# A change to a kernel

A Trainium2 kernel in Tile. Each change is traced through the code before it is run; then its result is given, and at the end why.

## The inputs

From the reference program:

~~~python
D_MODEL = 1024
BATCH = 1
SEQ = 1024
DEPTH = 1
CHUNK = 64
Q_BLOCK = 128
A_HEADS = 8
A_HEAD_DIM = 64
A_WIDTH = A_HEADS * A_HEAD_DIM
KV_LATENT = 128
IDX_HEADS = 8
IDX_DIM = 64
TOPK_MAX = 256
B_HEADS = 8
B_HEAD_DIM = 64
B_WIDTH = B_HEADS * B_HEAD_DIM
W_LORA = 64
A_LORA = 64
G_LORA = 128
D_FF = 4 * D_MODEL
RMS_EPS = 1e-6
GN_EPS = 64e-5
N_IN_A = A_WIDTH + KV_LATENT + IDX_HEADS * IDX_DIM + IDX_DIM + IDX_HEADS
N_IN_B = 3 * B_WIDTH + W_LORA + A_LORA + G_LORA
N_IN = N_IN_A + N_IN_B
MIX_WIDTH = A_WIDTH + B_WIDTH
kernel_name = 'hybrid_dsa_rwkv7_adaln_block'
_first_inputs = setup_inputs
~~~

The reference program's inputs, by name, type and shape:

~~~text
x: float32 [1, 1024, 1024]
c: float32 [1, 1024]
w_ada: float32 [1, 1024, 6144]
b_ada: float32 [1, 6144]
g_mix: float32 [1, 1024]
g_ffn: float32 [1, 1024]
w_in: float32 [1, 1024, 3016]
g_q: float32 [1, 64]
g_k: float32 [1, 64]
g_kv: float32 [1, 128]
w_uk: float32 [1, 128, 8, 64]
w_uv: float32 [1, 128, 8, 64]
mu_shift: float32 [1, 1792]
w0: float32 [1, 512]
w2: float32 [1, 64, 512]
a0: float32 [1, 512]
a2: float32 [1, 64, 512]
g2: float32 [1, 128, 512]
k_k: float32 [1, 512]
k_a: float32 [1, 512]
r_k: float32 [1, 8, 64]
ln_w: float32 [1, 512]
ln_b: float32 [1, 512]
w_out: float32 [1, 1024, 1024]
w_ff1: float32 [1, 1024, 4096]
w_ff2: float32 [1, 4096, 1024]
~~~

## The kernel

This version passes the check below. Parts that the changes do not touch are left out, as marked.

~~~python
import concourse.bass as bass
import concourse.tile as tile
from concourse import mybir
F32 = mybir.dt.float32
F32R = mybir.dt.float32r
BF16 = mybir.dt.bfloat16
I32 = mybir.dt.int32
AF = mybir.ActivationFunctionType
ALU = mybir.AluOpType
AX = mybir.AxisListType
PSUM = bass.MemoryType.PSUM
S = 1024
D = 1024
HALF = 512
FF = 4096
TOPK = 256
NEG = -1.0e30
EM05 = 0.6065306597126334
RMS_EPS = 1e-6
GN_EPS = 64e-5
LB = 1
XB = 1
OFF_B = 1224
C_Q, C_LAT, C_QI, C_KI = 0, 512, 640, 1152
PC = {}
# ... lines 26 to 30 left out
NPC = _n
CC = {}
_n = 0
for _name, _w in (("ident", 128), ("oblk", 128), ("tri", 128), ("zmask", 128), ("yinit", 256), ("ind", 32), ("sel", 128),
                  ("dmat", 128), ("cdiag", 128)):
    CC[_name] = (_n, _w)
    _n += _w
NCC = _n
def make_consts():
    import numpy as np
    c = np.zeros((128, NCC), np.float32)
    def put(name, a):
        o, w = CC[name]
        c[:, o:o + w] = a
    p = np.arange(128)
    put("ident", np.eye(128))
    put("oblk", (p[:, None] // 64 == p[None, :] // 64))
    same = p[:, None] // 64 == p[None, :] // 64
# ... lines 49 to 71 left out
MARKS, MK = [], [None]
def body(tc, I, out, dbg=None):
    nc = tc.nc
    V, G, A, T = nc.vector, nc.gpsimd, nc.scalar, nc.tensor
    from contextlib import ExitStack
    ctx = ExitStack()
    def mmul(out, lhsT, rhs, start=True, stop=True, **kw):
        r = T.matmul(out, lhsT, rhs, start=start, stop=stop, **kw)
        if MK[0]:
            MARKS.append((MK[0], int(r.ins.name.split("-")[1])))
            MK[0] = None
        return r
    def mark(n):
        MK[0] = n
    cst = ctx.enter_context(tc.tile_pool(name="cst", bufs=1))
    per = ctx.enter_context(tc.tile_pool(name="per", bufs=1))
    wp = ctx.enter_context(tc.tile_pool(name="wp", bufs=2))
    hp = ctx.enter_context(tc.tile_pool(name="hp", bufs=1))
    dp_cm = tc.tile_pool(name="dp", bufs=1)
    dp = dp_cm.__enter__()
    pm = ctx.enter_context(tc.tile_pool(name="pm", bufs=1, space=PSUM))
    BANKS = dict(mm=2, dx=1, f=2, c=2, o=1)
    def pst(tag):
        return pm.tile([128, 512], F32, name="ps_" + tag, tag=tag, bufs=BANKS[tag])
    con = cst.tile([128, NCC], F32, name="con")
    prm = cst.tile([128, NPC], F32, name="prm")
    nc.sync.dma_start(prm, I["prm"])
    nc.sync.dma_start(con, I["con"])
    def C(name, a=0, b=None):
        o, w = CC[name]
        return con[:, o + a:o + (w if b is None else b)]
    def P(name, a=0, b=None):
        o, w = PC[name]
        return prm[:, o + a:o + (w if b is None else b)]
    ident = C("ident")
    ones128 = cst.tile([128, 128], F32, name="ones128")
    V.memset(ones128, 1.0)
    epsr = cst.tile([128, 1], F32, name="epsr")
    V.memset(epsr, RMS_EPS)
    epsg = cst.tile([128, 1], F32, name="epsg")
    V.memset(epsg, GN_EPS)
    dmat = cst.tile([128, 128], BF16, name="dmat")
    V.tensor_copy(dmat, C("dmat"))
    nsl = cst.tile([128, 8, 128], BF16, name="nsl")
    for h in range(8):
        G.tensor_scalar(nsl[:, h, :], ident, -2.0 * 2.0 ** -(h + 1), 1.0, ALU.mult, ALU.mult)
    omu = cst.tile([128, 14], F32, name="omu")
    V.tensor_scalar(omu, P("mu"), -1.0, 1.0, ALU.mult, ALU.add)
    oka = cst.tile([128, 4], F32, name="oka")
    V.tensor_scalar(oka, P("k_a"), -1.0, 1.0, ALU.mult, ALU.add)
    gqk = cst.tile([128, 1], F32, name="gqk")
    V.tensor_tensor(gqk, P("g_q"), P("g_k"), ALU.mult)
    V.tensor_scalar(gqk, gqk, 0.125, None, ALU.mult)
    w2a = cst.tile([65, 512], F32, name="w2a")
    nc.sync.dma_start(w2a[0:64], I["w2"])
    nc.sync.dma_start(w2a[64:65], I["w0"])
    a2w = cst.tile([128, 512], F32, name="a2w")
    nc.sync.dma_start(a2w[64:128], I["a2"])
    g2w = cst.tile([128, 512], F32, name="g2w")
    nc.sync.dma_start(g2w, I["g2"])
    mod = per.tile([128, 48], F32, name="mod")
    lastp = per.tile([128, 2, 14], F32, name="lastp")
    V.memset(lastp[:, 0, :], 0.0)
    Hst = [per.tile([128, 2, 64], F32, name=f"H{j}") for j in range(4)]
    for j in range(4):
        V.memset(Hst[j], 0.0)
    wn = [per.tile([128, 4, 8], F32, name=f"wn{i}") for i in range(2)]
    mixd = tc.dram_tile([8, 128, S], F32, name="mixd")
    khd = tc.dram_tile([4, 128, S], F32, name="khd")
    qhd = tc.dram_tile([2, 4, 128, HALF], F32, name="qhd")
    rkvd = tc.dram_tile([12, 128, S], F32, name="rkvd")
    xwd = tc.dram_tile([128, S], F32, name="xwd")
    sgd = tc.dram_tile([128, S], F32, name="sgd")
    rnd = tc.dram_tile([8, S], F32, name="rnd")
    ssd = tc.dram_tile([8, S], F32, name="ssd")
    qid = tc.dram_tile([4, 128, S], F32, name="qid")
    kid = tc.dram_tile([64, S], F32, name="kid")
    vd = tc.dram_tile([S, 512], F32, name="vd")
    csil = cst.tile([128, 8, 32], F32, name="csil")
    V.memset(csil, 0.0)
    A.activation(csil[:, :, 0], P("c"), AF.Silu)
    g1 = per.tile([128, 16], F32, name="g1")
    def modulation(j, rp, bufs):
        mark('mod')
        pc = pst("dx")
        for nb in range(8):
            raw = rp.tile([128, 8, 128], F32, name="wraw", tag="wraw", bufs=bufs)
            col = j * 1024 + nb * 128
            nc.sync.dma_start(raw, I["w_ada"][:, col:col + 128].rearrange("(k p) n -> p k n", p=128))
            ps = pst("mm")
            for k in range(8):
                g = k % 4
                mmul(ps[32 * g:32 * g + 32, 0:128], csil[:, k, :], raw[:, k, :], start=(k < 4), stop=(k >= 4),
                     tile_position=(0, 32 * g))
            row = wp.tile([128, 128], F32, name="mrow", tag="mrow", bufs=2)
            A.copy(row, ps[:, 0:128])
            mmul(pc[:, nb:nb + 1], row, ones128[:, 0:1])
        V.tensor_tensor(mod[:, 8 * j:8 * j + 8], pc[:, 0:8], P("b_ada", 8 * j, 8 * j + 8), ALU.add)
    def mod_scale(n):
        sc = mod[:, 8:16] if n == 0 else mod[:, 32:40]
        gg = P("g_mix") if n == 0 else P("g_ffn")
        V.scalar_tensor_tensor(g1[:, 8 * n:8 * n + 8], sc, 1.0, gg, ALU.add, ALU.mult)
    def h_tiles(hp=hp):
        hh = hp.tile([128, 8, HALF], F32R, name="hh", tag="hh", bufs=1)
        hl = hp.tile([128, 8, HALF], F32R, name="hl", tag="hl", bufs=1)
        return hh, hl
    def norm_in(hf, xp, nb, tag):
        mark('norm%d' % hf)
        hh, hl = h_tiles()
        for tt in range(4):
            xin = xp.tile([128, D], F32, name="xin", tag="xin", bufs=nb)
            nc.sync.dma_start(xin, I["x"][hf * HALF + tt * 128:hf * HALF + tt * 128 + 128, :])
            jk = dp.tile([128, D], BF16, name="njk", tag="shy", bufs=2)
            ss = dp.tile([128, 2], F32, name="nss", tag="nss", bufs=2)
            A.activation(jk, xin, AF.Square, accum_out=ss[:, 0:1])
            A.activation(ss[:, 1:2], ss[:, 0:1], AF.Sqrt, scale=1.0 / D, bias=epsr)
            V.reciprocal(ss[:, 1:2], ss[:, 1:2])
            V.tensor_scalar(xin, xin, ss[:, 1:2], None, ALU.mult)
            for kk in range(2):
                ps = pst(tag)
                for k in range(4):
                    T.transpose(ps[:, k * 128:(k + 1) * 128], xin[:, (kk * 4 + k) * 128:(kk * 4 + k + 1) * 128], ident)
                v = xp.tile([128, 4, 128], F32, name="nv", tag="nv", bufs=nb)
                for k in range(4):
                    kx = kk * 4 + k
                    V.tensor_scalar(v[:, k, :], ps[:, k * 128:k * 128 + 128], g1[:, kx:kx + 1], mod[:, kx:kx + 1],
                                    ALU.mult, ALU.add)
                dst = (slice(None), slice(kk * 4, kk * 4 + 4), slice(tt * 128, tt * 128 + 128))
                A.copy(hh[dst], v)
                G.tensor_tensor(hl[dst], v, hh[dst].bitcast(F32), ALU.subtract)
        return hh, hl
    def load_xT(hf, xp):
        xT = xp.tile([128, 8, HALF], F32, name="xT", tag="xT", bufs=1)
        for tt in range(4):
            xin = xp.tile([128, D], F32, name="xin2", tag="xin2", bufs=XB)
            nc.sync.dma_start(xin, I["x"][hf * HALF + tt * 128:hf * HALF + tt * 128 + 128, :])
            for kk in range(2):
                ps = pst("dx")
                for k in range(4):
                    T.transpose(ps[:, k * 128:(k + 1) * 128], xin[:, (kk * 4 + k) * 128:(kk * 4 + k + 1) * 128], ident)
                A.copy(xT[:, kk * 4:kk * 4 + 4, tt * 128:tt * 128 + 128], ps.rearrange("p (k t) -> p k t", k=4))
        return xT
    def norm_T(xT, n, xp, hp):
        ps = pst("dx")
        for k in range(8):
            sq = xp.tile([128, HALF], F32, name="sq", tag="s2", bufs=3)
            A.activation(sq, xT[:, k, :], AF.Square)
            g = k % 4
            mmul(ps[32 * g:32 * g + 32, :], ones128[:, 0:32], sq, start=(k < 4), stop=(k >= 4),
                 tile_position=(0, 32 * g))
        part = xp.tile([128, HALF], F32, name="part", tag="s2", bufs=3)
        A.copy(part, ps)
        ps2 = pst("dx")
        mmul(ps2, C("sel"), part)
        rn = xp.tile([128, HALF], F32, name="rn", tag="rn", bufs=1)
        A.activation(rn, ps2, AF.Sqrt, scale=1.0 / D, bias=epsr)
        V.reciprocal(rn, rn)
        hh, hl = h_tiles(hp)
        for k in range(8):
            v = xp.tile([128, HALF], F32, name="hv", tag="s2", bufs=3)
            V.tensor_tensor(v, xT[:, k, :], rn, ALU.mult)
            V.tensor_scalar(v, v, g1[:, 8 * n + k:8 * n + k + 1], mod[:, 24 * n + k:24 * n + k + 1], ALU.mult, ALU.add)
            A.copy(hh[:, k, :], v)
            V.tensor_tensor(hl[:, k, :], v, hh[:, k, :].bitcast(F32), ALU.subtract)
        return hh, hl
    def load_w(w, row0, nk, col0, M):
        raw = wp.tile([128, 8, 128], F32, name="wraw", tag="wraw", bufs=2)
        nc.sync.dma_start(raw[:, 0:nk, 0:M],
                          w[row0:row0 + nk * 128, col0:col0 + M].rearrange("(k p) n -> p k n", p=128))
        hi = wp.tile([128, 8, 128], F32R, name="whi", tag="whi", bufs=2)
        lo = wp.tile([128, 8, 128], F32R, name="wlo", tag="wlo", bufs=2)
        A.copy(hi[:, 0:nk, 0:M], raw[:, 0:nk, 0:M])
        G.tensor_tensor(lo[:, 0:nk, 0:M], raw[:, 0:nk, 0:M], hi[:, 0:nk, 0:M].bitcast(F32), ALU.subtract)
        return hi, lo
    def dense(w, row0, nk, col0, M, rh, rl):
        hi, lo = load_w(w, row0, nk, col0, M)
        ps = pst("mm")
        for k in range(nk):
            mmul(ps[0:M], hi[:, k, 0:M], rh(k), start=(k == 0), stop=False)
            mmul(ps[0:M], hi[:, k, 0:M], rl(k), start=False, stop=False)
            mmul(ps[0:M], lo[:, k, 0:M], rh(k), start=False, stop=(k == nk - 1))
        return ps
    def proj(hf, hT, col0, M):
        return dense(I["w_in"], 0, 8, col0, M, lambda k: hT[0][:, k, :], lambda k: hT[1][:, k, :])
    def shifted(hf, hT, mi, col0, dst=None):
        ps = proj(hf, hT, OFF_B + col0, 128)
        t1 = dp.tile([128, HALF], F32, name="sh1", tag="sh1", bufs=2)
        A.activation(t1, ps, AF.Identity, scale=omu[:, mi:mi + 1])
        y = dst if dst is not None else dp.tile([128, HALF], F32, name="shy", tag="shy", bufs=2)
        mu = P("mu", mi, mi + 1)
        V.scalar_tensor_tensor(y[:, 1:HALF], ps[:, 0:HALF - 1], mu, t1[:, 1:HALF], ALU.mult, ALU.add)
        V.scalar_tensor_tensor(y[:, 0:1], lastp[:, hf, mi:mi + 1], mu, t1[:, 0:1], ALU.mult, ALU.add)
        if hf == 0:
            A.copy(lastp[:, 1, mi:mi + 1], ps[:, HALF - 1:HALF])
        return y
    def stat(ps, src, j):
        mmul(ps[0:8, :], C("ind", 8 * j, 8 * j + 8), src, start=(j == 0), stop=(j == 3))
    def inverse(ps, sl, floor, scale, bias):
        st = dp.tile([8, HALF], F32, name="stt", tag="fsq", bufs=2)
        A.copy(st, ps[0:8, :])
        nc.sync.dma_start(ssd[:, sl], st)
        r = dp.tile([128, 32], F32, name="sti", tag="sti", bufs=2)
        nc.sync.dma_start(r, ssd[:, sl].rearrange("r (q n) -> r q n", n=32))
        A.activation(r, r, AF.Sqrt, scale=scale, bias=bias)
        if floor:
            V.tensor_scalar(r, r, floor, None, ALU.max)
        V.reciprocal(r, r)
        nc.sync.dma_start(rnd[:, sl].rearrange("r (q n) -> r q n", n=32), r)
    def spread(dst, j, sl):
        for h in range(2):
            nc.sync.dma_start(dst[h * 64:h * 64 + 64], rnd[2 * j + h:2 * j + h + 1, sl].to_broadcast([64, HALF]))
    def rwkv_proj(hf, hT):
        mark('bproj%d' % hf)
        sl = slice(hf * HALF, hf * HALF + HALF)
        pss = pst("dx")
        for i, nm in ((1, "k"), (0, "r"), (2, "v")):
            if i == 0:
                y = shifted(hf, hT, 0, 1536)
                A.activation(y[0:64], y[0:64], AF.Tanh)
                nc.sync.dma_start(xwd[:, sl], y)
                y = shifted(hf, hT, 1, 1664)
                A.activation(y, y, AF.Sigmoid)
                nc.sync.dma_start(sgd[:, sl], y)
            for j in range(4):
                y = shifted(hf, hT, 2 + i * 4 + j, i * 512 + j * 128)
                nc.sync.dma_start(rkvd[i * 4 + j, :, sl], y)
                if i == 1:
                    sq = dp.tile([128, HALF], F32, name="fsq", tag="fsq", bufs=2)
                    A.activation(sq, y, AF.Square, scale=P("k_k", j, j + 1))
                    stat(pss, sq, j)
            if i == 1:
                inverse(pss, sl, 1e-12, 1.0, 0.0)
    def c3(x):
        return x.rearrange("p (c t) -> p c t", t=64)
    def flat(x):
        return x.rearrange("p a b -> p (a b)")
    def rwkv_feat(hf, j, L4, bd, gp, rp):
        mark('feat%d%d' % (hf, j))
        tw, xa, sg = L4
        sl = slice(hf * HALF, hf * HALF + HALF)
        def tmp(nm, tag=None, bufs=1):
            return rp.tile([128, HALF], F32, name=nm, tag=tag or nm, bufs=bufs)
        rT, kT = tmp("rT"), tmp("kT")
        v2 = rp.tile([128, 8, 2, 64], F32, name="v2", tag="v2", bufs=1)
        nc.sync.dma_start(kT, rkvd[4 + j, :, sl])
        nc.sync.dma_start(rT, rkvd[j, :, sl])
        for d in range(2):
            nc.sync.dma_start(v2[:, :, d, :], c3(rkvd[8 + j, :, sl]))
        KR, Lb = (gp.tile([128, 8, 2, 64], F32, name=n, tag=n, bufs=2) for n in ("KR", "Lb"))
        WC = gp.tile([128, 8], F32, name="WC", tag="WC", bufs=2)
        bvs = gp.tile([128, HALF], F32, name="bvs", tag="bvs", bufs=3)
        sig = rp.tile([128, 4, 128], F32, name="sig", tag="sig", bufs=1)
        ps = pst("f")
        for tt in range(4):
            mmul(ps[:, tt * 128:tt * 128 + 128], tw[:, tt * 128:tt * 128 + 128], w2a[:, j * 128:j * 128 + 128])
        A.activation(sig, ps.rearrange("p (a b) -> p a b", a=4), AF.Sigmoid)
        prn = tmp("prn")
        spread(prn, j, sl)
        kap = tmp("kap")
        V.scalar_tensor_tensor(kap, kT, P("k_k", j, j + 1), prn, ALU.mult, ALU.mult)
        pa = pst("f")
        mmul(pa, a2w[64:128, j * 128:j * 128 + 128], xa[64:128, :])
        aT = tmp("aT")
        A.activation(aT, pa, AF.Sigmoid, bias=P("a0", j, j + 1))
        kp = tmp("kp")
        A.activation(kp, aT, AF.Identity, scale=P("k_a", j, j + 1), bias=oka[:, j:j + 1])
        G.tensor_tensor(kp, kp, kT, ALU.mult)
        bT = aT
        G.tensor_tensor(bT, kap, aT, ALU.mult)
        rk = tmp("rk", "Bh")
        V.scalar_tensor_tensor(rk, rT, P("r_k", j, j + 1), kp, ALU.mult, ALU.mult)
        pb = pst("f")
        mmul(pb, C("oblk"), rk)
        V.tensor_tensor(c3(bvs), c3(pb), v2[:, :, 0, :], ALU.mult)
        pw = pst("f")
        for tt in range(4):
            mmul(pw[:, tt * 128:tt * 128 + 128], sig[:, tt, :], C("tri"))
        wi, wr = tmp("wincl"), tmp("wrec", bufs=2)
        A.activation(wi, pw, AF.Exp, scale=-EM05)
        A.activation(wr, pw, AF.Exp, scale=EM05)
        wi3 = c3(wi)
        V.tensor_copy(WC, wi3[:, :, 63])
        V.tensor_tensor(KR[:, :, 0, 1:64], c3(kap)[:, :, 1:64], wi3[:, :, 0:63], ALU.mult)
        V.tensor_copy(KR[:, :, 0, 0], c3(kap)[:, :, 0])
        G.tensor_tensor(KR[:, :, 1, :], c3(rT), wi3, ALU.mult)
        Bh, Kh = tmp("Bh"), wr
        V.tensor_tensor(Bh, bT, wr, ALU.mult)
        G.tensor_tensor(Kh, kp, wr, ALU.mult)
        gram(Bh, KR, Lb, "f")
        BKs = rp.tile([128, 8, 2, 64], F32, name="BKs", tag="BKs", bufs=1)
        wcb = WC.unsqueeze(2).to_broadcast([128, 8, 64])
        G.tensor_tensor(BKs[:, :, 0, :], c3(Bh), wcb, ALU.mult)
        G.tensor_tensor(BKs[:, :, 1, :], c3(Kh), wcb, ALU.mult)
        return dict(KR=KR, Lb=Lb, WC=WC, bvs=bvs, Kh=Kh, BKs=BKs, v2=v2, **{n: t[j % len(t)] for n, t in bd.items()})
    def gram(src, KR, dst, tag):
        for u in (0, 4):
            pz = pst(tag)
            for c in range(4):
                cc = u + c
                for h in range(2):
                    r = slice(h * 64, h * 64 + 64)
                    mmul(pz[r, c * 128:c * 128 + 128], src[r, cc * 64:cc * 64 + 64], flat(KR[r, cc, :, :]),
                         tile_position=(h * 64, h * 64))
            V.tensor_tensor(dst[:, u:u + 4, :, :].rearrange("p a b c -> p a (b c)"),
                            pz.rearrange("p (a b) -> p a b", a=4),
                            C("zmask").unsqueeze(1).to_broadcast([128, 4, 128]), ALU.mult)
    def rwkv_feat2(hf, j, R, gp):
        R["Mt"] = Mt = gp.tile([128, 8, 2, 64], F32, name="Mt", tag="Mt", bufs=1)
        R["BKn"] = BKn = gp.tile([128, 8, 128], F32, name="BKn", tag="BKn", bufs=1)
        R["UV"] = UV = gp.tile([128, 8, 128], F32, name="UV", tag="UV", bufs=1)
# ... lines 382 to 396 left out
    def rwkv_inv(hf, j, R, rp):
        mark('inv%d%d' % (hf, j))
        Lb, TT = R["Lb"], R["TT"]
        Ld = rp.tile([128, 8, 32], F32, name="Ld", tag="Ld", bufs=1)
# ... lines 401 to 404 left out
        Lu = rp.tile([128, 32, 32], F32, name="Lu", tag="Lu", bufs=1)
        V.transpose(Lu, Ld.rearrange("p u t -> p t u").unsqueeze(2).to_broadcast([128, 32, 4, 8]))
        Y = rp.tile([128, 32, 8], F32, name="Y", tag="Y", bufs=1)
        V.tensor_copy(Y.rearrange("p a b -> p (a b)"), C("yinit"))
        tmp = rp.tile([128, 128], F32, name="ytmp", tag="ytmp", bufs=1)
# ... lines 410 to 421 left out
        AT = rp.tile([128, 8, 32], F32, name="AT", tag="AT", bufs=1)
# ... lines 423 to 426 left out
        Gs = rp.tile([128, 8, 32], F32, name="Gs", tag="Gs", bufs=1)
# ... lines 428 to 444 left out
    def rwkv_chain(hf, j, R, rp):
# ... lines 446 to 448 left out
        On = rp.tile([128, 4, 2, 64], F32, name="On", tag="On", bufs=2)
        for c in range(8):
# ... lines 451 to 458 left out
            for h in range(2):
                A.copy(Ub[h * 64:h * 64 + 64, h, :], pu[0:64, h * 64:h * 64 + 64])
            mmul(ph[:, 0:128], BKn[:, c, :], UV[:, c, :])
            mmul(px[64:128, 0:128], Lb[:, c, 1, :], flat(Ub), start=False, stop=True, tile_position=(0, 64),
# ... lines 463 to 467 left out
            p = (c % 2) * 64
            A.copy(On[p:p + 64, c // 2, :, :].rearrange("p b c -> p (b c)"), px[64:128, 0:128])
        return On
    def rwkv_out(hf, j, R, On, sg, rp):
        mark('rout%d%d' % (hf, j))
        O16 = On.rearrange("p a c d -> p (a c) d")
        st = rp.tile([128, 2, 8], F32, name="gst", tag="gst", bufs=2)
        V.tensor_reduce(st[:, 0, :], O16, AX.X, ALU.add)
        V.tensor_scalar(st[:, 0, :], st[:, 0, :], 1.0 / 64, None, ALU.mult)
        V.tensor_tensor(O16, O16, st[:, 0, :].unsqueeze(2).to_broadcast([128, 8, 64]), ALU.subtract)
        sq = rp.tile([128, 8, 64], F32, name="gsq", tag="gsq", bufs=1)
        A.activation(sq, O16, AF.Square)
        V.tensor_reduce(st[:, 1, :], sq, AX.X, ALU.add)
        A.activation(st[:, 1, :], st[:, 1, :], AF.Sqrt, scale=1.0 / 64, bias=epsg)
        V.reciprocal(st[:, 1, :], st[:, 1, :])
        G.tensor_tensor(O16, O16, st[:, 1, :].unsqueeze(2).to_broadcast([128, 8, 64]), ALU.mult)
        pn = pst("c")
        for cp in range(4):
            T.transpose(pn[:, cp * 128:cp * 128 + 128], On[:, cp, :, :].rearrange("p a b -> p (a b)"), ident)
        ob = rp.tile([128, HALF], F32, name="ob", tag="gsq", bufs=1)
        A.activation(ob, pn, AF.Identity, scale=P("ln_w", j, j + 1), bias=P("ln_b", j, j + 1))
        G.tensor_tensor(ob, ob, R["bvs"], ALU.add)
        pg = pst("c")
# ... lines 491 to 493 left out
    def attn_proj(hf, hT):
        mark('aproj%d' % hf)
        t0 = hf * HALF
        sl = slice(t0, t0 + HALF)
        def t2(nm, tag, bufs=2):
            return dp.tile([128, HALF], F32, name=nm, tag=tag, bufs=bufs)
        def stats(x, j, pss):
            s2 = t2("asq", "fsq")
            A.activation(s2, x, AF.Square)
            stat(pss, s2, j)
        def rescale(pss, gcol, dst):
            inverse(pss, sl, None, 1.0 / 64, epsr)
            for j in range(4):
                y = t2("ary", "shy")
                nc.sync.dma_start(y, dst(j))
                pb = t2("arb", "sh1")
                spread(pb, j, sl)
                if gcol is None:
                    V.tensor_tensor(y, y, pb, ALU.mult)
                else:
                    V.scalar_tensor_tensor(y, y, gcol, pb, ALU.mult, ALU.mult)
                nc.sync.dma_start(dst(j), y)
        ps = proj(hf, hT, C_KI, 72)
        kx = t2("kx", "shy")
        A.copy(kx[0:72], ps[0:72])
        nc.sync.dma_start(kid[:, sl], kx[0:64])
        pw = pst("dx")
        for tt in range(4):
            T.transpose(pw[:, tt * 128:tt * 128 + 72], kx[0:72, tt * 128:tt * 128 + 128], ident[0:72, 0:72])
        A.mul(wn[hf], pw.rearrange("p (a b) -> p a b", a=4)[:, :, 64:72], 512.0 ** -0.5)
        for j in range(4):
            ps = proj(hf, hT, C_QI + j * 128, 128)
            qr = t2("qir", "shy")
            A.copy(qr, ps)
            nc.sync.dma_start(qid[j, :, sl], qr)
        ps = proj(hf, hT, C_LAT, 128)
        craw = t2("craw", "shy")
        A.copy(craw, ps)
        sq = t2("asq", "fsq")
        A.activation(sq, ps, AF.Square)
        pc = pst("dx")
        mmul(pc, ones128, sq)
        rn = t2("arn", "arn", 1)
        A.activation(rn, pc, AF.Sqrt, scale=1.0 / 128, bias=epsr)
        V.reciprocal(rn, rn)
        cT = t2("cT", "cT", 1)
        V.scalar_tensor_tensor(cT, craw, P("g_kv"), rn, ALU.mult, ALU.mult)
        wkv = wp.tile([128, 2, 512], F32, name="wkv", tag="wraw", bufs=2)
        nc.sync.dma_start(wkv[:, 0, :], I["w_uk"])
        nc.sync.dma_start(wkv[:, 1, :], I["w_uv"])
        pss = pst("dx")
        for j in range(4):
            pk = pst("mm")
            mmul(pk, wkv[:, 0, j * 128:j * 128 + 128], cT)
            kr = t2("kr0", "shy")
            A.copy(kr, pk)
            stats(kr, j, pss)
            nc.sync.dma_start(khd[j, :, sl], kr)
        for tt in range(4):
            pv = pst("mm")
            mmul(pv, cT[:, tt * 128:tt * 128 + 128], wkv[:, 1, :])
            vs = t2("vs", "sh1")
            A.copy(vs, pv)
            nc.sync.dma_start(vd[t0 + tt * 128:t0 + tt * 128 + 128, :], vs)
        rescale(pss, None, lambda j: khd[j, :, sl])
        pss = pst("dx")
        for j in range(4):
            ps = proj(hf, hT, C_Q + j * 128, 128)
            qr = t2("qr0", "shy")
            A.copy(qr, ps)
            stats(qr, j, pss)
            nc.sync.dma_start(qhd[hf, j], qr)
        rescale(pss, gqk, lambda j: qhd[hf, j])
    def indexer(hf, ap, mp):
        mark('idx%d' % hf)
        def width(b):
            return (4 * hf + b + 1) * 128
        masks = []
        for b in range(4):
            mk = mp.tile([128, width(b)], BF16, name=f"mk{b}", tag=f"mk{b}", bufs=1)
            masks.append(mk)
        blocks = [b for b in range(4) if 4 * hf + b >= 2]
        for b in range(4):
            if b not in blocks:
                W = width(b)
# ... lines 579 to 583 left out
        SW = (hf + 1) * HALF
        kir = ap.tile([128, S], F32, name="kir", tag="kir", bufs=1)
        for r in (0, 64):
            nc.sync.dma_start(kir[r:r + 64, 0:SW], kid[:, 0:SW])
        kiH = ap.tile([128, S], F32R, name="kiH", tag="kiH", bufs=1)
        kiL = ap.tile([64, S], F32R, name="kiL", tag="kiL", bufs=1)
        A.copy(kiH[:, 0:SW], kir[:, 0:SW])
        V.tensor_tensor(kiL[:, 0:SW], kir[0:64, 0:SW], kiH[0:64, 0:SW].bitcast(F32), ALU.subtract)
        for b in blocks:
            s_ = ap.tile([128, width(b)], F32, name=f"sc{b}", tag=f"sc{b}", bufs=1)
            sc[b] = s_
        for h in range(8):
            qr = ap.tile([64, HALF], F32, name="iqr", tag="iqr", bufs=2)
            nc.sync.dma_start(qr, qid[h // 2, (h % 2) * 64:(h % 2) * 64 + 64, hf * HALF:hf * HALF + HALF])
            qs = ap.tile([128, HALF], F32R, name="iqs", tag="iqs", bufs=2)
            A.copy(qs[0:64], qr)
            V.tensor_tensor(qs[64:128], qr, qs[0:64].bitcast(F32), ALU.subtract)
            for b in blocks:
                W = width(b)
                s_ = sc[b]
                for c0 in range(0, W, 512):
# ... lines 605 to 609 left out
                    rl = ap.tile([128, 512], F32, name="rl", tag="rl", bufs=3)
                    A.activation(rl[:, 0:n], ps[:, 0:n], AF.Relu)
                    if h == 0:
                        V.tensor_scalar(s_[:, c0:c0 + n], rl[:, 0:n], wn[hf][:, b, 0:1], None, ALU.mult)
                    else:
                        V.scalar_tensor_tensor(s_[:, c0:c0 + n], rl[:, 0:n], wn[hf][:, b, h:h + 1],
                                               s_[:, c0:c0 + n], ALU.mult, ALU.add)
# ... lines 617 to 621 left out
        jk = ap.tile([128, S], BF16, name="jk", tag="jk", bufs=1)
        jka = ap.tile([128, S], BF16, name="jka", tag="jka", bufs=1)
        def small(nm, n, dt=F32):
            return ap.tile([128, n], dt, name=nm, tag=nm, bufs=1)
        top = {}
        for b in vb:
            tp = ap.tile([128, width(b)], BF16, name=f"top{b}", tag=f"top{b}", bufs=1)
# ... lines 629 to 677 left out
        zer = ap.tile([128, S], BF16, name="zer", tag="zer", bufs=1)
        V.memset(zer, 0.0)
        for i, b in enumerate(blocks):
            W = width(b)
# ... lines 682 to 687 left out
            eq = ap.tile([128, S], BF16, name="eq", tag="eq", bufs=1)
# ... lines 689 to 694 left out
    def attention(hf, masks, ap):
        mark('attn%d' % hf)
        SW = (hf + 1) * HALF
        klo = [ap.tile([65, S], F32R, name=f"klo{h}", tag=f"klo{h}", bufs=1) for h in range(2)]
        qlo = [ap.tile([65, HALF], F32R, name=f"q2{h}", tag=f"q2{h}", bufs=1) for h in range(2)]
        for h in range(2):
            G.dma_start(klo[h][64:65, :], I["spos"])
        for j in range(4):
            vj = ap.tile([128, 8, 128], F32, name="vj", tag="vj", bufs=1)
# ... lines 704 to 706 left out
            for h in range(2):
                hr = slice(h * 64, h * 64 + 64)
                kr = ap.tile([128, S], F32, name="kr", tag="kr", bufs=1)
                nc.sync.dma_start(kr[0:64, 0:SW], khd[j, hr, 0:SW])
                nc.sync.dma_start(kr[64:128, 0:SW], khd[j, hr, 0:SW])
                k1 = ap.tile([128, S], F32R, name=f"kh{h}", tag=f"kh{h}", bufs=1)
# ... lines 713 to 715 left out
                qr = ap.tile([64, HALF], F32, name="qr", tag="qr", bufs=2)
                nc.sync.dma_start(qr, qhd[hf, j, hr, :])
                q1 = ap.tile([128, HALF], F32R, name=f"qs{h}", tag=f"qs{h}", bufs=1)
# ... lines 719 to 725 left out
            for b in range(4):
                i = 4 * hf + b
                W = (i + 1) * 128
                tq = slice(b * 128, b * 128 + 128)
                PT = []
                for h in range(2):
                    hd = 2 * j + h
                    L = ap.tile([128, S], F32, name="L", tag="L", bufs=2)
                    m2 = ap.tile([128, 4], F32, name="m2", tag="m2", bufs=4)
# ... lines 735 to 746 left out
                    if npc == 2:
                        V.tensor_scalar(m2[:, 2:3], m2[:, 0:1], m2[:, 1:2], -1.0, ALU.max, ALU.mult)
                    else:
                        V.tensor_scalar(m2[:, 2:3], m2[:, 0:1], -1.0, None, ALU.mult)
                    A.activation(L[:, 0:W], L[:, 0:W], AF.Exp, bias=m2[:, 2:3], accum_out=m2[:, 3:4])
                    V.reciprocal(m2[:, 3:4], m2[:, 3:4])
                    G.tensor_scalar(L[:, 0:W], L[:, 0:W], m2[:, 3:4], 1.0, ALU.mult, ALU.mult)
                    pT = ap.tile([128, S], F32, name=f"PT{h}", tag=f"PT{h}", bufs=1)
                    for pc in range(npc):
# ... lines 756 to 758 left out
                        for s in range(n // 128):
                            T.transpose(px[:, s * 128:s * 128 + 128], L[:, c0 + s * 128:c0 + s * 128 + 128], ident)
                        (A.copy if (pc + h) % 2 else V.tensor_copy)(pT[:, c0:c0 + n], px[:, 0:n])
                    PT.append(pT)
                for s in range(i + 1):
# ... lines 764 to 766 left out
            oa = ap.tile([128, HALF], F32, name="oa", tag="oa", bufs=2)
            A.copy(oa, po)
            nc.sync.dma_start(mixd[j, :, hf * HALF:hf * HALF + HALF], oa)
    def out_proj(hf, xp, hp):
        mark('oproj%d' % hf)
        xT = load_xT(hf, xp)
        mh = hp.tile([128, 8, HALF], F32R, name="hh", tag="hh", bufs=1)
        ml = hp.tile([128, 8, HALF], F32R, name="hl", tag="hl", bufs=1)
        for k in range(8):
            v = xp.tile([128, HALF], F32, name="hv", tag="s2", bufs=3)
            nc.sync.dma_start(v, mixd[k, :, hf * HALF:hf * HALF + HALF])
            A.copy(mh[:, k, :], v)
            V.tensor_tensor(ml[:, k, :], v, mh[:, k, :].bitcast(F32), ALU.subtract)
        for d in range(8):
            ps = dense(I["w_out"], 0, 8, d * 128, 128, lambda k: mh[:, k, :], lambda k: ml[:, k, :])
            V.scalar_tensor_tensor(xT[:, d, :], ps, mod[:, 16 + d:17 + d], xT[:, d, :], ALU.mult, ALU.add)
        return xT
    def ffn(hf, xT, fp, xp, hp):
        mark('ffn%d' % hf)
        hT = norm_T(xT, 1, xp, hp)
        GF = 4
        for fg in range(FF // 128 // GF):
            uh, ul = [], []
            for f in range(GF):
                ps = dense(I["w_ff1"], 0, 8, (fg * GF + f) * 128, 128,
                           lambda k: hT[0][:, k, :], lambda k: hT[1][:, k, :])
                r = fp.tile([128, HALF], F32, name="ur", tag="s2", bufs=3)
                A.activation(r, ps, AF.Relu)
                a = fp.tile([128, HALF], F32R, name="uh", tag="uh", bufs=6)
                b = fp.tile([128, HALF], F32R, name="ul", tag="ul", bufs=6)
                A.activation(a, r, AF.Square)
                V.tensor_tensor(r, r, r, ALU.mult)
                V.tensor_tensor(b, r, a.bitcast(F32), ALU.subtract)
                uh.append(a)
                ul.append(b)
            for d in range(8):
                ps = dense(I["w_ff2"], fg * GF * 128, GF, d * 128, 128, lambda k: uh[k], lambda k: ul[k])
                V.scalar_tensor_tensor(xT[:, d, :], ps, mod[:, 40 + d:41 + d], xT[:, d, :], ALU.mult, ALU.add)
        for tt in range(4):
            o = xp.tile([128, D], F32, name="xout", tag="xin2", bufs=XB)
            for kk in range(2):
                ps = pst("f" if hf else "dx")
                for k in range(4):
                    T.transpose(ps[:, k * 128:k * 128 + 128], xT[:, kk * 4 + k, tt * 128:tt * 128 + 128], ident)
                (A.copy if kk else V.tensor_copy)(o[:, kk * 512:kk * 512 + 512], ps)
            nc.sync.dma_start(out[0, hf * HALF + tt * 128:hf * HALF + tt * 128 + 128, :], o)
    with tc.tile_pool(name="m0", bufs=1, reuse_waits="tile") as xp:
        modulation(1, xp, 12)
        modulation(0, xp, 12)
        mod_scale(0)
    with tc.tile_pool(name="nx", bufs=1, reuse_waits="tile") as xp:
        hT0 = norm_in(0, xp, 2, "f")
    dpc = [hT0, None]
    def rwkv(hf):
        with tc.tile_pool(name=f"rg{hf}", bufs=1, reuse_waits="tile") as gp:
            with tc.tile_pool(name=f"rf{hf}", bufs=1, reuse_waits="tile") as rp:
                sl = slice(hf * HALF, hf * HALF + HALF)
                tw = rp.tile([65, HALF], F32, name="tw", tag="tw")
                xa = rp.tile([128, HALF], F32, name="xa", tag="xa")
                sg = rp.tile([128, HALF], F32, name="sg", tag="sg")
                G.memset(tw[64:65], 1.0)
                nc.sync.dma_start(tw[0:64], xwd[0:64, sl])
                nc.sync.dma_start(xa[64:128], xwd[64:128, sl])
                nc.sync.dma_start(sg, sgd[:, sl])
                bd = dict(Vbd=[gp.tile([128, 8, 2, 64], F32, name="Vbd")],
                          TT=[gp.tile([128, 8, 64], F32, name=f"TT{i}") for i in range(2)],
                          Xb=[gp.tile([128, 2, 64], F32, name=f"Xb{i}") for i in range(2)],
                          Ub=[gp.tile([128, 2, 64], F32, name=f"Ub{i}") for i in range(2)])
                for ts in bd.values():
                    for t in ts:
                        G.memset(t, 0.0)
                L4 = (tw, xa, sg)
                R, On = {}, {}
                R[0] = rwkv_feat(hf, 0, L4, bd, gp, rp)
                rwkv_inv(hf, 0, R[0], rp)
                R[1] = rwkv_feat(hf, 1, L4, bd, gp, rp)
                for j in range(4):
                    rwkv_feat2(hf, j, R[j], gp)
                    On[j] = rwkv_chain(hf, j, R[j], rp)
                    if j > 0:
                        rwkv_out(hf, j - 1, R[j - 1], On[j - 1], sg, rp)
                    if j < 3:
                        rwkv_inv(hf, j + 1, R[j + 1], rp)
                    if j < 2:
                        R[j + 2] = rwkv_feat(hf, j + 2, L4, bd, gp, rp)
                rwkv_out(hf, 3, R[3], On[3], sg, rp)
    def attn(hf):
        with tc.tile_pool(name=f"mk{hf}", bufs=1, reuse_waits="tile") as mp:
            with tc.tile_pool(name=f"ix{hf}", bufs=1, reuse_waits="tile") as ap:
                masks = indexer(hf, ap, mp)
            with tc.tile_pool(name=f"at{hf}", bufs=1, reuse_waits="tile") as ap:
                attention(hf, masks, ap)
    rwkv_proj(0, hT0)
    rwkv(0)
    attn_proj(0, hT0)
    attn(0)
    hT1 = norm_in(1, dp, 1, "dx")
    rwkv_proj(1, hT1)
    rwkv(1)
    attn_proj(1, hT1)
    dp_cm.__exit__(None, None, None)
    with tc.tile_pool(name="ff0", bufs=1, reuse_waits="tile") as fp:
        attn(1)
        for j in range(2, 6):
            modulation(j, wp, 2)
        mod_scale(1)
        with tc.tile_pool(name="ff1", bufs=1, reuse_waits="tile") as fq:
            ffn(0, out_proj(0, fp, hp), fp, fp, hp)
            ffn(1, out_proj(1, fq, fq), fp, fq, fq)
    ctx.close()
def _layout(inp):
    import numpy as np
    def cols(a):
        a = np.asarray(a, np.float32).reshape(-1)
        return a.reshape(-1, 128).T
    mu = np.asarray(inp["mu_shift"]).reshape(-1)
    order = np.concatenate([mu[1536:1664], mu[1664:1792], mu[0:1536]])
    parts = dict(g_mix=cols(inp["g_mix"]), g_ffn=cols(inp["g_ffn"]), b_ada=cols(inp["b_ada"]), c=cols(inp["c"]),
                 mu=cols(order), k_k=cols(inp["k_k"]), k_a=cols(inp["k_a"]), r_k=cols(inp["r_k"]),
                 ln_w=cols(inp["ln_w"]), ln_b=cols(inp["ln_b"]), a0=cols(inp["a0"]),
                 g_q=np.tile(np.asarray(inp["g_q"]).reshape(-1, 1), (2, 1)),
                 g_k=np.tile(np.asarray(inp["g_k"]).reshape(-1, 1), (2, 1)),
                 g_kv=np.asarray(inp["g_kv"]).reshape(-1, 1))
    prm = np.zeros((128, NPC), np.float32)
    for n, a in parts.items():
        o, w = PC[n]
        prm[:, o:o + w] = a
    arr = dict(x=np.asarray(inp["x"])[0], w_ada=np.asarray(inp["w_ada"])[0], w_in=np.asarray(inp["w_in"])[0],
               w_out=np.asarray(inp["w_out"])[0], w_ff1=np.asarray(inp["w_ff1"])[0],
               w_ff2=np.asarray(inp["w_ff2"])[0], w2=np.asarray(inp["w2"])[0], w0=np.asarray(inp["w0"]).reshape(1, 512),
               a2=np.asarray(inp["a2"])[0], g2=np.asarray(inp["g2"])[0],
               w_uk=np.asarray(inp["w_uk"])[0].reshape(128, 512), w_uv=np.asarray(inp["w_uv"])[0].reshape(128, 512),
               prm=prm, con=make_consts(), spos=np.arange(S, dtype=np.float32).reshape(1, S))
    return {k: np.ascontiguousarray(v) for k, v in arr.items()}
def kernel(**inputs):
# ... lines 902 to 906 left out
    arrays, I = {}, {}
    for n, a in arr.items():
        arrays[f"in_{n}_dram"] = a
        I[n] = nc.dram_tensor(f"in_{n}_dram", a.shape, mybir.dt.from_np(a.dtype), kind="ExternalInput").ap()
    out = nc.dram_tensor("out_0_dram", (1, S, D), F32, kind="ExternalOutput").ap()
# ... lines 912 to 916 left out
~~~

## The check

Each version is built for the chip and then run in the instruction-level simulator with its race detector on. The run must end, and the outputs must be finite and agree with the reference within bounds. A version can fail by a data race, a semaphore race, a deadlock, NaN or inf, wrong values, a read of memory that it has not written, or a refusal by the build. The simulator fills memory that was never written with NaN and refuses most reads of bytes that still belong to an earlier tile. Tile gives a tile its slot at its first write; tiles of one tag take their slots in the order in which the code first writes them, while other ready work may be reordered; a deadlock over slots is found when the kernel is built.

## Change 1, to the kernel above

~~~diff
--- before.py
+++ after.py
@@ -19,7 +19,8 @@
 RMS_EPS = 1e-6
 GN_EPS = 64e-5
 LB = 1
-XB = 1
+SB = 2
+UB = 4
 OFF_B = 1224
 C_Q, C_LAT, C_QI, C_KI = 0, 512, 640, 1152
 PC = {}
@@ -142,8 +143,8 @@
     rkvd = tc.dram_tile([12, 128, S], F32, name="rkvd")
     xwd = tc.dram_tile([128, S], F32, name="xwd")
     sgd = tc.dram_tile([128, S], F32, name="sgd")
-    rnd = tc.dram_tile([8, S], F32, name="rnd")
-    ssd = tc.dram_tile([8, S], F32, name="ssd")
+    rnd = [tc.dram_tile([8, S], F32, name=f"rnd{i}") for i in range(3)]
+    ssd = [tc.dram_tile([8, S], F32, name=f"ssd{i}") for i in range(3)]
     qid = tc.dram_tile([4, 128, S], F32, name="qid")
     kid = tc.dram_tile([64, S], F32, name="kid")
     vd = tc.dram_tile([S, 512], F32, name="vd")
@@ -203,23 +204,24 @@
     def load_xT(hf, xp):
         xT = xp.tile([128, 8, HALF], F32, name="xT", tag="xT", bufs=1)
         for tt in range(4):
-            xin = xp.tile([128, D], F32, name="xin2", tag="xin2", bufs=XB)
-            nc.sync.dma_start(xin, I["x"][hf * HALF + tt * 128:hf * HALF + tt * 128 + 128, :])
             for kk in range(2):
+                xin = xp.tile([128, HALF], F32, name="xin2", tag="s2", bufs=SB)
+                row = hf * HALF + tt * 128
+                nc.sync.dma_start(xin, I["x"][row:row + 128, kk * 512:kk * 512 + 512])
                 ps = pst("dx")
                 for k in range(4):
-                    T.transpose(ps[:, k * 128:(k + 1) * 128], xin[:, (kk * 4 + k) * 128:(kk * 4 + k + 1) * 128], ident)
+                    T.transpose(ps[:, k * 128:(k + 1) * 128], xin[:, k * 128:(k + 1) * 128], ident)
                 A.copy(xT[:, kk * 4:kk * 4 + 4, tt * 128:tt * 128 + 128], ps.rearrange("p (k t) -> p k t", k=4))
         return xT
     def norm_T(xT, n, xp, hp):
         ps = pst("dx")
         for k in range(8):
-            sq = xp.tile([128, HALF], F32, name="sq", tag="s2", bufs=3)
+            sq = xp.tile([128, HALF], F32, name="sq", tag="s2", bufs=SB)
             A.activation(sq, xT[:, k, :], AF.Square)
             g = k % 4
             mmul(ps[32 * g:32 * g + 32, :], ones128[:, 0:32], sq, start=(k < 4), stop=(k >= 4),
                  tile_position=(0, 32 * g))
-        part = xp.tile([128, HALF], F32, name="part", tag="s2", bufs=3)
+        part = xp.tile([128, HALF], F32, name="part", tag="s2", bufs=SB)
         A.copy(part, ps)
         ps2 = pst("dx")
         mmul(ps2, C("sel"), part)
@@ -228,7 +230,7 @@
         V.reciprocal(rn, rn)
         hh, hl = h_tiles(hp)
         for k in range(8):
-            v = xp.tile([128, HALF], F32, name="hv", tag="s2", bufs=3)
+            v = xp.tile([128, HALF], F32, name="hv", tag="s2", bufs=SB)
             V.tensor_tensor(v, xT[:, k, :], rn, ALU.mult)
             V.tensor_scalar(v, v, g1[:, 8 * n + k:8 * n + k + 1], mod[:, 24 * n + k:24 * n + k + 1], ALU.mult, ALU.add)
             A.copy(hh[:, k, :], v)
@@ -266,20 +268,20 @@
         return y
     def stat(ps, src, j):
         mmul(ps[0:8, :], C("ind", 8 * j, 8 * j + 8), src, start=(j == 0), stop=(j == 3))
-    def inverse(ps, sl, floor, scale, bias):
+    def inverse(ps, i, sl, floor, scale, bias):
         st = dp.tile([8, HALF], F32, name="stt", tag="fsq", bufs=2)
         A.copy(st, ps[0:8, :])
-        nc.sync.dma_start(ssd[:, sl], st)
+        nc.sync.dma_start(ssd[i][:, sl], st)
         r = dp.tile([128, 32], F32, name="sti", tag="sti", bufs=2)
-        nc.sync.dma_start(r, ssd[:, sl].rearrange("r (q n) -> r q n", n=32))
+        nc.sync.dma_start(r, ssd[i][:, sl].rearrange("r (q n) -> r q n", n=32))
         A.activation(r, r, AF.Sqrt, scale=scale, bias=bias)
         if floor:
             V.tensor_scalar(r, r, floor, None, ALU.max)
         V.reciprocal(r, r)
-        nc.sync.dma_start(rnd[:, sl].rearrange("r (q n) -> r q n", n=32), r)
-    def spread(dst, j, sl):
+        nc.sync.dma_start(rnd[i][:, sl].rearrange("r (q n) -> r q n", n=32), r)
+    def spread(dst, i, j, sl):
         for h in range(2):
-            nc.sync.dma_start(dst[h * 64:h * 64 + 64], rnd[2 * j + h:2 * j + h + 1, sl].to_broadcast([64, HALF]))
+            nc.sync.dma_start(dst[h * 64:h * 64 + 64], rnd[i][2 * j + h:2 * j + h + 1, sl].to_broadcast([64, HALF]))
     def rwkv_proj(hf, hT):
         mark('bproj%d' % hf)
         sl = slice(hf * HALF, hf * HALF + HALF)
@@ -300,7 +302,7 @@
                     A.activation(sq, y, AF.Square, scale=P("k_k", j, j + 1))
                     stat(pss, sq, j)
             if i == 1:
-                inverse(pss, sl, 1e-12, 1.0, 0.0)
+                inverse(pss, 0, sl, 1e-12, 1.0, 0.0)
     def c3(x):
         return x.rearrange("p (c t) -> p c t", t=64)
     def flat(x):
@@ -320,13 +322,13 @@
         KR, Lb = (gp.tile([128, 8, 2, 64], F32, name=n, tag=n, bufs=2) for n in ("KR", "Lb"))
         WC = gp.tile([128, 8], F32, name="WC", tag="WC", bufs=2)
         bvs = gp.tile([128, HALF], F32, name="bvs", tag="bvs", bufs=3)
-        sig = rp.tile([128, 4, 128], F32, name="sig", tag="sig", bufs=1)
+        sig = rp.tile([128, 4, 128], F32, name="sig", tag="wincl", bufs=1)
         ps = pst("f")
         for tt in range(4):
             mmul(ps[:, tt * 128:tt * 128 + 128], tw[:, tt * 128:tt * 128 + 128], w2a[:, j * 128:j * 128 + 128])
         A.activation(sig, ps.rearrange("p (a b) -> p a b", a=4), AF.Sigmoid)
-        prn = tmp("prn")
-        spread(prn, j, sl)
+        prn = tmp("prn", "aT")
+        spread(prn, 0, j, sl)
         kap = tmp("kap")
         V.scalar_tensor_tensor(kap, kT, P("k_k", j, j + 1), prn, ALU.mult, ALU.mult)
         pa = pst("f")
@@ -501,13 +503,13 @@
             s2 = t2("asq", "fsq")
             A.activation(s2, x, AF.Square)
             stat(pss, s2, j)
-        def rescale(pss, gcol, dst):
-            inverse(pss, sl, None, 1.0 / 64, epsr)
+        def rescale(i, pss, gcol, dst):
+            inverse(pss, i, sl, None, 1.0 / 64, epsr)
             for j in range(4):
                 y = t2("ary", "shy")
                 nc.sync.dma_start(y, dst(j))
                 pb = t2("arb", "sh1")
-                spread(pb, j, sl)
+                spread(pb, i, j, sl)
                 if gcol is None:
                     V.tensor_tensor(y, y, pb, ALU.mult)
                 else:
@@ -555,7 +557,7 @@
             vs = t2("vs", "sh1")
             A.copy(vs, pv)
             nc.sync.dma_start(vd[t0 + tt * 128:t0 + tt * 128 + 128, :], vs)
-        rescale(pss, None, lambda j: khd[j, :, sl])
+        rescale(1, pss, None, lambda j: khd[j, :, sl])
         pss = pst("dx")
         for j in range(4):
             ps = proj(hf, hT, C_Q + j * 128, 128)
@@ -563,7 +565,7 @@
             A.copy(qr, ps)
             stats(qr, j, pss)
             nc.sync.dma_start(qhd[hf, j], qr)
-        rescale(pss, gqk, lambda j: qhd[hf, j])
+        rescale(2, pss, gqk, lambda j: qhd[hf, j])
     def indexer(hf, ap, mp):
         mark('idx%d' % hf)
         def width(b):
@@ -773,7 +775,7 @@
         mh = hp.tile([128, 8, HALF], F32R, name="hh", tag="hh", bufs=1)
         ml = hp.tile([128, 8, HALF], F32R, name="hl", tag="hl", bufs=1)
         for k in range(8):
-            v = xp.tile([128, HALF], F32, name="hv", tag="s2", bufs=3)
+            v = xp.tile([128, HALF], F32, name="hv", tag="s2", bufs=SB)
             nc.sync.dma_start(v, mixd[k, :, hf * HALF:hf * HALF + HALF])
             A.copy(mh[:, k, :], v)
             V.tensor_tensor(ml[:, k, :], v, mh[:, k, :].bitcast(F32), ALU.subtract)
@@ -781,19 +783,21 @@
             ps = dense(I["w_out"], 0, 8, d * 128, 128, lambda k: mh[:, k, :], lambda k: ml[:, k, :])
             V.scalar_tensor_tensor(xT[:, d, :], ps, mod[:, 16 + d:17 + d], xT[:, d, :], ALU.mult, ALU.add)
         return xT
-    def ffn(hf, xT, fp, xp, hp):
+    def ffn(hf, xT, hT, fp, xp, hook=None):
         mark('ffn%d' % hf)
-        hT = norm_T(xT, 1, xp, hp)
         GF = 4
         for fg in range(FF // 128 // GF):
+            if hook and fg == 6:
+                hook()
+                mark('ffn%d' % hf)
             uh, ul = [], []
             for f in range(GF):
                 ps = dense(I["w_ff1"], 0, 8, (fg * GF + f) * 128, 128,
                            lambda k: hT[0][:, k, :], lambda k: hT[1][:, k, :])
-                r = fp.tile([128, HALF], F32, name="ur", tag="s2", bufs=3)
+                r = fp.tile([128, HALF], F32, name="ur", tag="s2", bufs=SB)
                 A.activation(r, ps, AF.Relu)
-                a = fp.tile([128, HALF], F32R, name="uh", tag="uh", bufs=6)
-                b = fp.tile([128, HALF], F32R, name="ul", tag="ul", bufs=6)
+                a = fp.tile([128, HALF], F32R, name="uh", tag="uh", bufs=UB)
+                b = fp.tile([128, HALF], F32R, name="ul", tag="ul", bufs=UB)
                 A.activation(a, r, AF.Square)
                 V.tensor_tensor(r, r, r, ALU.mult)
                 V.tensor_tensor(b, r, a.bitcast(F32), ALU.subtract)
@@ -803,13 +807,14 @@
                 ps = dense(I["w_ff2"], fg * GF * 128, GF, d * 128, 128, lambda k: uh[k], lambda k: ul[k])
                 V.scalar_tensor_tensor(xT[:, d, :], ps, mod[:, 40 + d:41 + d], xT[:, d, :], ALU.mult, ALU.add)
         for tt in range(4):
-            o = xp.tile([128, D], F32, name="xout", tag="xin2", bufs=XB)
             for kk in range(2):
+                o = xp.tile([128, HALF], F32, name="xout", tag="s2", bufs=SB)
                 ps = pst("f" if hf else "dx")
                 for k in range(4):
                     T.transpose(ps[:, k * 128:k * 128 + 128], xT[:, kk * 4 + k, tt * 128:tt * 128 + 128], ident)
-                (A.copy if kk else V.tensor_copy)(o[:, kk * 512:kk * 512 + 512], ps)
-            nc.sync.dma_start(out[0, hf * HALF + tt * 128:hf * HALF + tt * 128 + 128, :], o)
+                (A.copy if kk else V.tensor_copy)(o, ps)
+                row = hf * HALF + tt * 128
+                nc.sync.dma_start(out[0, row:row + 128, kk * 512:kk * 512 + 512], o)
     with tc.tile_pool(name="m0", bufs=1, reuse_waits="tile") as xp:
         modulation(1, xp, 12)
         modulation(0, xp, 12)
@@ -859,20 +864,25 @@
     rwkv_proj(0, hT0)
     rwkv(0)
     attn_proj(0, hT0)
+    for j in range(2, 6):
+        modulation(j, wp, 2)
+    mod_scale(1)
+    hT1 = norm_in(1, dp, 1, "dx")
     attn(0)
-    hT1 = norm_in(1, dp, 1, "dx")
     rwkv_proj(1, hT1)
-    rwkv(1)
     attn_proj(1, hT1)
     dp_cm.__exit__(None, None, None)
     with tc.tile_pool(name="ff0", bufs=1, reuse_waits="tile") as fp:
+        rwkv(1)
         attn(1)
-        for j in range(2, 6):
-            modulation(j, wp, 2)
-        mod_scale(1)
         with tc.tile_pool(name="ff1", bufs=1, reuse_waits="tile") as fq:
-            ffn(0, out_proj(0, fp, hp), fp, fp, hp)
-            ffn(1, out_proj(1, fq, fq), fp, fq, fq)
+            st = []
+            def second():
+                xT = out_proj(1, fq, fq)
+                st.extend([xT, norm_T(xT, 1, fq, fq)])
+            xT = out_proj(0, fp, hp)
+            ffn(0, xT, norm_T(xT, 1, fp, hp), fp, fp, second)
+            ffn(1, st[0], st[1], fp, fq)
     ctx.close()
 def _layout(inp):
     import numpy as np
~~~

### Trace

1. The diff, in order.
   - Constants: `XB` goes; `SB = 2` and `UB = 4` come.
   - `rnd` and `ssd` become lists of three DRAM tiles each.
   - `load_xT` loads half rows `[128, 512]` under tag `s2`.
   - `norm_T`, `out_proj` and `ffn` use `s2` with 2 slots instead of 3.
   - `inverse`, `spread` and `rescale` take an index 0, 1 or 2.
   - `rwkv_feat`: `sig` moves to tag `wincl`, `prn` to tag `aT`, one slot each.
   - `ffn` takes `hT` ready made, has a hook at `fg == 6`, uses 4 slots for `uh` and `ul`, and stores half rows.
   - Order: `modulation(2..5)`, `mod_scale(1)` and `norm_in(1)` go before `attn(0)`; `rwkv(1)` goes after the `dp` exit, inside `ff0`; `out_proj(1)` and its `norm_T` run from the hook.

2. Names. Does any use of `XB` survive? Its two printed uses, `xin2` and `xout`, are both replaced. `UB` does not clash with the dict key `Ub`. Every printed caller of `inverse` (one in `rwkv_proj`, one in `rescale`) and of `spread` (one in `rwkv_feat`, one in `rescale`) passes the index. Left-out lines of several functions cannot be checked for further uses.

3. DRAM statistics. `rwkv(1)` now runs after `attn_proj(1)`. Would its `spread(prn, 0, j, sl)` read attention's norms? `rwkv_proj(1)` writes `rnd[0][:, 512:1024]`; `attn_proj(1)` writes `rnd[1]` and `rnd[2]`. With one `rnd` the move would have read wrong values; the split closes it. Half 1 of `rnd[0]` and of `xwd`, `sgd`, `rkvd` is written in `rwkv_proj(1)`, which still precedes `rwkv(1)`. These are Tile's DRAM tiles, so the store and the later load are a tracked write and read with a semaphore between them. The Trainium skill's DMA page requires such a completion wait for a DMA that reads what an earlier one wrote, since queue placement alone is not a substitute.

4. `sig` in tag `wincl`. For j=0: `sig` is written by the Sigmoid from bank tag `f`, and read by four `mmul(pw[...], sig[:, tt, :], C("tri"))`. Then `A.activation(wi, pw, ...)` writes the same slot. Could `wi` need its slot before `sig` is free? Its source is `pw`, complete only after the last read of `sig`, so no cycle. For j=1 `sig` waits for `wi`'s readers (`WC`, two KR products), all already issued in j=0. Sizes agree: 4*128 = 512 floats.

5. `prn` in tag `aT`. `spread` writes both 64-row halves; the `kap` product reads `prn`; then `A.activation(aT, pa, ...)` takes the slot. `pa` depends on `a2w` and `xa`, not on the slot, so ACT waits only for `kap` on VectorE, whose inputs are DMAs. Does VectorE sit behind something that needs `aT`? In code order `kap` comes before every reader of `aT`. In j=1 the `spread` waits for `Bh = bT * wr` of j=0. No later instruction is needed for that release, so the wait ends.

6. `s2` with 2 slots. `load_xT`: trip (tt=0, kk=0) slot 0, (0,1) slot 1, (1,0) slot 0 after four transposes; the last, (3,1), slot 1. Slice `k * 128` runs to 512, matching the tile. `norm_T`: eight `sq` alternate; `part` takes slot 0 after `sq` 6's matmul; `hv` at k=0 then slot 1. At most one such tile is live by need, so two suffice. In `ffn`, `ur` is consumed before the next; `xout` is wholly written by a `[128, 512]` copy before its DMA, in both `kk`.

7. `uh`/`ul` with 4 slots, GF = 4. fg=0 fills slots 0–3; all eight `d` read them. fg=1, f=0 needs slot 0, free after the d=7 matmuls. Those are issued on PE before fg=1's matmuls. Is a `mm` bank held that d=7 needs? Code-order first writes give d=7 its bank first. At fg=7 the same holds. It costs overlap, not progress.

8. The hook. At fg=6 all `uh` of fg=5 have had their readers issued, and `uh, ul` are reset after the hook. `second` uses `fq`: `xT`, `hh`, `hl`, `s2`, `rn`. `mh` and `hh` share one slot there: `norm_T` writes `hh` after `dense` has read `mh` for all d. `hT` of `ffn(0)` lies in `hp`, untouched. `norm_T` takes `dx` twice, with `part` copied out between. `ffn(1, st[0], st[1], ...)` is evaluated after `ffn(0)` returns, so `st` has two entries. `mixd` is filled by `rwkv` and `attn` of both halves earlier.

9. Earlier modulation and `norm_in(1)`. `mod_scale(1)` writes `g1[:, 8:16]` from `mod[:, 32:40]`, set by `modulation(4)`. `norm_in` reads `g1[:, 0:8]` and `mod[:, 0:8]`: disjoint. `hh`/`hl` in `hp` wait for `attn_proj(0)`'s last read of `hT0`; `attn(0)`, as printed, uses no `hT`. `modulation`'s `pc` holds the sole `dx` bank for eight trips, and its trips use `mm`, not `dx`. Each start-flag column matmul clears bits, not data, as the skill's PSUM page says, so earlier columns survive.

10. State. `Hst` is advanced by `rwkv(0)` then `rwkv(1)`; `lastp[:, 1]` is set in `rwkv_proj(0)` before `rwkv_proj(1)`. `attn(0)` reads half 0 of `khd`, `kid` by the printed slices; `attn_proj(1)` writes half 1.

11. Space. `rwkv(1)` leaves `dp` (about 22 to 23 KiB) and sits on `fp`: 16+4+2+8+8 = 38 KiB. It saves 4 KiB by steps 4 and 5, so the net growth is about 12 KiB. Printed tiles: base pools near 75, `fp` 38, `rg` near 44, `rf` near 47, about 204 KiB of roughly 208. In bytes: `wp` 25,600; `hp` 32,768; `fp` 38,912; `con` 4,736; `w2a`, `a2w`, `g2w` 6,144; `nsl` 2,048; `csil` 1,024; `Hst` 2,048. Left-out lines of `rwkv_feat2`, `rwkv_inv`, `rwkv_chain` and `rwkv_out` may allocate more, so the total cannot be formed. The final stage, 75+38+54, is well inside.

12. Weighing. The riskiest new access is `rwkv(1)` reading `rnd` after `attn_proj(1)`, closed by `spread(prn, 0, j, sl)` on its own DRAM tile. No ordering or value fault follows from the printed lines. The open danger is a build refusal for space while `rwkv(1)` sits on `ff0`; the printed tiles still fit. A pass is the forecast.

Verdict before the run: it passes the check (chance of passing: 74 in 100).

### Result

The version passed the check.

## Why change 1 passed

A near version produced NaN or inf:

~~~text
NonfiniteError: ytmp_6117 has 242 nonfinite elements, 3.501157407407408%
~~~

From that version to this one:

~~~diff
--- before.py
+++ after.py
@@ -144,6 +144,6 @@
     xwd = tc.dram_tile([128, S], F32, name="xwd")
     sgd = tc.dram_tile([128, S], F32, name="sgd")
-    rnd = tc.dram_tile([8, S], F32, name="rnd")
-    ssd = tc.dram_tile([8, S], F32, name="ssd")
+    rnd = [tc.dram_tile([8, S], F32, name=f"rnd{i}") for i in range(3)]
+    ssd = [tc.dram_tile([8, S], F32, name=f"ssd{i}") for i in range(3)]
     qid = tc.dram_tile([4, 128, S], F32, name="qid")
     kid = tc.dram_tile([64, S], F32, name="kid")
@@ -269,18 +269,18 @@
     def stat(ps, src, j):
         mmul(ps[0:8, :], C("ind", 8 * j, 8 * j + 8), src, start=(j == 0), stop=(j == 3))
-    def inverse(ps, sl, floor, scale, bias):
+    def inverse(ps, i, sl, floor, scale, bias):
         st = dp.tile([8, HALF], F32, name="stt", tag="fsq", bufs=2)
         A.copy(st, ps[0:8, :])
-        nc.sync.dma_start(ssd[:, sl], st)
+        nc.sync.dma_start(ssd[i][:, sl], st)
         r = dp.tile([128, 32], F32, name="sti", tag="sti", bufs=2)
-        nc.sync.dma_start(r, ssd[:, sl].rearrange("r (q n) -> r q n", n=32))
+        nc.sync.dma_start(r, ssd[i][:, sl].rearrange("r (q n) -> r q n", n=32))
         A.activation(r, r, AF.Sqrt, scale=scale, bias=bias)
         if floor:
             V.tensor_scalar(r, r, floor, None, ALU.max)
         V.reciprocal(r, r)
-        nc.sync.dma_start(rnd[:, sl].rearrange("r (q n) -> r q n", n=32), r)
-    def spread(dst, j, sl):
+        nc.sync.dma_start(rnd[i][:, sl].rearrange("r (q n) -> r q n", n=32), r)
+    def spread(dst, i, j, sl):
         for h in range(2):
-            nc.sync.dma_start(dst[h * 64:h * 64 + 64], rnd[2 * j + h:2 * j + h + 1, sl].to_broadcast([64, HALF]))
+            nc.sync.dma_start(dst[h * 64:h * 64 + 64], rnd[i][2 * j + h:2 * j + h + 1, sl].to_broadcast([64, HALF]))
     def rwkv_proj(hf, hT):
         mark('bproj%d' % hf)
@@ -303,5 +303,5 @@
                     stat(pss, sq, j)
             if i == 1:
-                inverse(pss, sl, 1e-12, 1.0, 0.0)
+                inverse(pss, 0, sl, 1e-12, 1.0, 0.0)
     def c3(x):
         return x.rearrange("p (c t) -> p c t", t=64)
@@ -329,5 +329,5 @@
         A.activation(sig, ps.rearrange("p (a b) -> p a b", a=4), AF.Sigmoid)
         prn = tmp("prn", "aT")
-        spread(prn, j, sl)
+        spread(prn, 0, j, sl)
         kap = tmp("kap")
         V.scalar_tensor_tensor(kap, kT, P("k_k", j, j + 1), prn, ALU.mult, ALU.mult)
@@ -504,11 +504,11 @@
             A.activation(s2, x, AF.Square)
             stat(pss, s2, j)
-        def rescale(pss, gcol, dst):
-            inverse(pss, sl, None, 1.0 / 64, epsr)
+        def rescale(i, pss, gcol, dst):
+            inverse(pss, i, sl, None, 1.0 / 64, epsr)
             for j in range(4):
                 y = t2("ary", "shy")
                 nc.sync.dma_start(y, dst(j))
                 pb = t2("arb", "sh1")
-                spread(pb, j, sl)
+                spread(pb, i, j, sl)
                 if gcol is None:
                     V.tensor_tensor(y, y, pb, ALU.mult)
@@ -558,5 +558,5 @@
             A.copy(vs, pv)
             nc.sync.dma_start(vd[t0 + tt * 128:t0 + tt * 128 + 128, :], vs)
-        rescale(pss, None, lambda j: khd[j, :, sl])
+        rescale(1, pss, None, lambda j: khd[j, :, sl])
         pss = pst("dx")
         for j in range(4):
@@ -566,5 +566,5 @@
             stats(qr, j, pss)
             nc.sync.dma_start(qhd[hf, j], qr)
-        rescale(pss, gqk, lambda j: qhd[hf, j])
+        rescale(2, pss, gqk, lambda j: qhd[hf, j])
     def indexer(hf, ap, mp):
         mark('idx%d' % hf)
~~~

The change moves `rwkv(1)` behind `attn_proj(1)`. Both use the same half, `sl` = 512 to 1024. In `rwkv_feat`, the load of `prn` takes the reciprocal norms that `rwkv_proj(1)` stored through `inverse`. In between, `rescale` calls `inverse` twice for the latent keys and the queries. With a single `rnd`, those two calls overwrite the same columns, so `prn` would hold attention's factors.

The line that keeps it right is `spread(prn, 0, j, sl)` together with `inverse(pss, 0, sl, 1e-12, 1.0, 0.0)`: entry 0 belongs to the RWKV path, entries 1 and 2 to `rescale`.

The near version differs only in lacking this split. Its message, `ytmp_6117 has 242 nonfinite elements`, names the tile `ytmp` of `rwkv_inv`, which works on `Lb`. `Lb` comes from `gram(Bh, KR, Lb, "f")`, and both operands carry `kap`, scaled by `prn`. Likely, keys of the wrong norm make the inverse's recurrence grow until it overflows. The rule comes from the code: a scratch buffer whose reader moves past a later writer needs its own storage. Tile orders accesses in the new order and cannot restore the old value.

On a chip. No chip run of this version is shown, and a pass in the simulator leaves that open.

The trace in hindsight. The forecast was right. Step 3 decided it: it named the overwritten norms and the split that closes them. It foresaw "wrong values"; the near run's message is nonfinite elements in `ytmp`.

Step 11 is a rough sum with left-out lines behind it; the accepted build settles space. The accepted build and finished run also settle the slot doubts of steps 4 to 8. Step 2's doubt about unseen uses of the old names is settled too.

Step 9's "as printed, uses no `hT`" holds: `attn(0)` passes none. Steps 2, 10 and 11 rested partly on left-out lines.

To carry over. When a block is moved past another that shares a scratch buffer, list every writer of that buffer between the old and new place of the read, and check that the reader's bytes have their own storage.
